# A change to a kernel

A Trainium2 kernel in raw Bass. Each change is traced through the code before it is run; then its result is given, and at the end why.

## The inputs

From the reference program:

~~~python
D_MODEL = 1024
BATCH = 1
SEQ = 512
DEPTH = 2
DEC_BATCH = 8
DEC_SEQ = 1
PAST_LEN = 1024
PAGE_SIZE = 128
N_A = DEPTH // 2
HEAD_DIM = 64
MIX_WIDTH = D_MODEL
MEM_HEADS = 4
MEM_WIDTH = MEM_HEADS * HEAD_DIM
SEQ_WIDTH = MIX_WIDTH - MEM_WIDTH
SSM_GROUP = 16
SSM_GROUPS = SEQ_WIDTH // SSM_GROUP
SSM_STATE = 64
FOX_HEADS = SEQ_WIDTH // HEAD_DIM
N_MEM = 256
D_FF = (11 * D_MODEL) // 4
CONV_W = 3
Q_BLOCK = 128
EPS = 1e-6
NEG_INF = -1e30
EIG_CLIP = -1e-4
ATTN_SCALE = HEAD_DIM ** -0.5
kernel_name = 's5_fox_yoco_decoder_step'
F32 = jnp.float32
~~~

The reference program's inputs, by name, type and shape:

~~~text
x_prompt: float32 [1, 512, 1024]
x_sample: float32 [8, 1, 1024]
state_ssm_re: float32 [1, 8, 48, 64]
state_ssm_im: float32 [1, 8, 48, 64]
cache_k: float32 [80, 128, 12, 64]
cache_v: float32 [80, 128, 12, 64]
cache_logf: float32 [80, 128, 12]
cache_mem_k: float32 [2, 8, 256, 4, 64]
cache_mem_v: float32 [2, 8, 256, 4, 64]
state_ffn_conv: float32 [2, 8, 2, 5632]
page_table: int32 [8, 8]
mem_prompt: float32 [1, 256, 1024]
w_in: float32 [2, 1024, 1024]
w_out: float32 [2, 1024, 1024]
norm_mix_pre: float32 [2, 1024]
norm_mix_post: float32 [2, 1024]
norm_ffn_pre: float32 [2, 1024]
norm_ffn_post: float32 [2, 1024]
mem_norm: float32 [2, 1024]
w_mem_kv: float32 [2, 1024, 512]
lam_re: float32 [1, 48, 64]
lam_im: float32 [1, 48, 64]
log_dt: float32 [1, 48]
b_re: float32 [1, 48, 64, 16]
b_im: float32 [1, 48, 64, 16]
c_re: float32 [1, 48, 16, 64]
c_im: float32 [1, 48, 16, 64]
d_skip: float32 [1, 768]
w_glu: float32 [1, 768, 768]
b_glu: float32 [1, 768]
kv_norm: float32 [1024]
w_kv: float32 [1024, 1548]
b_f: float32 [12]
w_up: float32 [2, 1024, 5632]
conv_w: float32 [2, 3, 5632]
conv_b: float32 [2, 5632]
w_down: float32 [2, 2816, 1024]
~~~

## The kernel

This version passes the check below. Parts that the changes do not touch are left out, as marked.

~~~python
import math
from contextlib import ExitStack
import numpy as np
import concourse.bass as bass
from concourse import mybir
F32 = mybir.dt.float32
F32R = mybir.dt.float32r
BF16 = mybir.dt.bfloat16
I32 = mybir.dt.int32
ALU = mybir.AluOpType
ACT = mybir.ActivationFunctionType
AX = mybir.AxisListType
P = 128
T = 512
NB = 8
NT = T + NB
# ... lines 17 to 22 left out
SEQW = 768
KS = SEQW // P
HEADS = 12
MEMH = 4
DH = 64
NMEM = 256
PAST = 1024
PAGE = 128
PAGES = PAST // PAGE
GROUPS, STATE, CH = 48, 64, 16
PAIRS = GROUPS // 2
CHUNK = 8
NCH = T // CHUNK
THIRDS = 3
TP = PAIRS // THIRDS
TG = GROUPS // THIRDS
# ... lines 39 to 47 left out
    def do(self, ins):
        self.n += 1
        ins.then_inc(self.step, 1)
        self.last = (self.step, self.n)
# ... lines 52 to 54 left out
    def mark(self, sem):
        self.sync()
        self.eng.sem_inc(sem, 1)
    def sync(self):
        self.eng.wait_ge(*self.last)
def phases():
    out = [("win0", KD, 8), ("memkv0", KD, 4), ("memkv1", KD, 4), ("glu", KS, 6), ("wout0", KD, 8)]
# ... lines 62 to 72 left out
def same_side(a):
    return [8 * (a // 2) + 2 * n + a % 2 for n in range(4)]
def misc_jobs():
    jobs = [("lam",), ("rows",), ("xsT",)] + [("xT", k) for k in range(KD)] + [("ms", "x0", 0), ("ms", "x0", 1)]
    jobs += [("memT", a) for a in range(4)] + [("conv", l, a) for l in range(2) for a in range(2)]
    jobs += [("cT", 0), ("ms_mem",)] + [("state", l, a) for l in range(2) for a in range(2)]
    jobs += [("h0", ri, a) for ri in range(2) for a in range(2)]
# ... lines 80 to 87 stand in the diff
    jobs += [("mq", 0, b) for b in range(TG // 4, NB)]
    for l in range(2):
        if l == 0:
            jobs += [("mmaxT", l), ("mmax", l), ("mden", l), ("mpv", l), ("mfin", l)]
        else:
            jobs += [("qrow", l, a) for a in range(2)] + [("q", b, a) for b in range(2) for a in range(2)]
            jobs += [("qrow", l, 2)]
            for m in range(12):
                jobs += [("kvtok", m), ("kvsamp", m)]
                jobs += [("logf",)] * (m == LOGF_AT) + [("dtot",), ("dc", 0)] * (m == DECAY_AT) + [("dc", 1)] * (m == DECAY_AT + 1)
                jobs += [("q", b, a) for b in Q_PANEL if Q_PANEL[b] == m for a in range(2)]
            jobs += [("mpv", l), ("fpv", PV_BESIDE), ("mfin", l), ("fpv", PV_BESIDE + 1)]
        jobs += [("ms", f"o{l}", 0), ("ms", f"o{l}", 1), ("ms", f"f{l}", 0), ("ms", f"f{l}", 1)]
        jobs += [("cout", l, a) for a in range(KF * 2 // 4)]
        jobs += [("ms", f"d{l}", 0), ("ms", f"d{l}", 1)]
        if l == 0:
            jobs += [("ms", "x1", 0), ("ms", "x1", 1)]
    jobs += [("yT", c, a) for c, a in TURNED_OUT]
    return {name: j for j, name in enumerate(jobs)}
# ... lines 107 to 111 left out
FOX_PAIRS = HEADS // 2
def score_banks(l):
    out = []
    for p in range(FOX_PAIRS if l else 0):
# ... lines 116 to 118 left out
    for p in range(FOX_PAIRS, FOX_PAIRS + MEMH // 2):
        out += [(p, ((e, 2 * a, 0, 256), (e, 2 * a + 1, 256, 256))) for e in range(2) for a in range(2)]
    return out
BANKS = [score_banks(l) for l in range(2)]
NBANKS = [len(b) for b in BANKS]
LAST = [{p: n for n, (p, _) in enumerate(b)} for b in BANKS]
# ... lines 125 to 131 stand in the diff
EXTRA = range(12, 16)
TURNED_PAGE = 16
LF_HEAD = 8
K_EARLY = 30
# ... lines 136 to 138 left out
SPLITS_KV = 6 * KD + 3 * KS
# ... lines 140 to 154 left out
def page_loads():
# ... lines 156 to 167 left out
    free.update({b: FIRST[1][FOX_PAIRS] - 1 for b in EXTRA})
# ... lines 169 to 177 left out
def pair_count(l, p):
    return p + MEMH // 2 if l else p - FOX_PAIRS
def stat_cols(units):
    u = sorted(2 * qi + e for e, qi, _, _ in units)
    return slice(u[0], u[-1] + 1, u[-1] - u[0] or 1)
# ... lines 183 to 185 left out
def page_buffer(n):
    return PAGE_BUFFER[n]
def page_use(n):
    return sum(b == page_buffer(n) for _, b in PAGE_LOADS[0:LOADED_AT[n] + 1])
# ... lines 190 to 196 stand in the diff
    jobs = []
    for n in range(STEPS[1]):
        jobs += [("q", b, a) for b in Q_STEP if Q_STEP[b] == n for a in range(2)]
        jobs += [("OT", 1, p) for p in LAST[1] if n == LAST[1][p] + 2]
        for i, at in enumerate(SOFT_AT):
            jobs += [("fmaxT", i)] * (n == at + 1) + [("fmax", i)] * (n == at + 2) + [("fden", i)] * (n == at + 4)
        jobs += [("fpv", b) for b in range(PV_BESIDE) if n == PV_AT[4 * b + 3] + 1]
        jobs += [("mq", 1, b) for b in MQ_AT.get(n, ())]
        jobs += [("mmaxT", 1)] * (n == MS_AT + 1) + [("mmax", 1)] * (n == MS_AT + 2) + [("mden", 1)] * (n == MS_AT + 4)
    return {name: j for j, name in enumerate(jobs)}
def program(nc, I, O):
# ... lines 208 to 210 left out
    with ctx:
# ... lines 212 to 226 left out
        stats_at = nc.sbuf_base
# ... lines 228 to 232 left out
        rstd_mem = sb("rstd_mem", [P, NMEM])
# ... lines 234 to 253 left out
        class Arena:
            def __init__(self, at, top):
                self.at, self.top = at, top
            def __call__(self, name, shape, dt=F32):
                size = (int(np.prod(shape[1:])) * 4 + 31) // 32 * 32
                assert self.at + size <= self.top, (name, self.at + size - self.top)
                t = nc.alloc_sbuf_tensor_at(name, shape, dt, offset=self.at)
                self.at += size
                return t
# ... lines 263 to 265 left out
        split = Arena(start, top)
# ... lines 267 to 271 left out
        rows = nc.alloc_sbuf_tensor_at("rows", [100, P], F32, offset=y_at)
        mem_sq = nc.alloc_sbuf_tensor_at("mem_sq", [P, KD, NMEM], F32, offset=y_at + 4 * 4 * NT)
        a = Arena(mem_kT_at, mem_tok_at + 4 * 2 * 512)
        crow = a("crow", [88, 4, P])
        srow = a("srow", [P, 2, 6, P])
        memT = nc.alloc_sbuf_tensor_at("memT", [P, KD, NMEM], F32, offset=mem_tok_at + 4 * 2 * 512)
        e = Arena(early, top)
        lam = e("lam", [P, P])
        hrow = e("hrow", [96, 2, 2, P])
        s5s = e("s5s", [P, 16, PAIRS])
        pw_r = e("pw_r", [P, PAIRS, CHUNK + 1])
# ... lines 283 to 288 stand in the diff
        bp_at = a.at
        x_tok = nc.alloc_sbuf_tensor_at("x_tok", [P, 4, D], F32, offset=bp_at)
        bp = a("bp", [P, 2, TP, CHUNK * CH])
        bp_end = a.at
        cp = [a("cp0", [P, 2, TP, (CHUNK + 1) * CH])]
        tables_at = a.at
        mem_in = nc.alloc_sbuf_tensor_at("mem_in", [P, 2, D], F32, offset=a.at)
        e_r = a("e_r", [P, PAIRS, NCH])
        e_i = a("e_i", [P, PAIRS, NCH])
        lrow = nc.alloc_sbuf_tensor_at("lrow", [P, P], F32, offset=a.at)
        dtrow = nc.alloc_sbuf_tensor_at("dtrow", [PAIRS, 2], F32, offset=a.at + 4 * P)
        e_tmp = a("e_tmp", [P, PAIRS * NCH // 4])
        xs_tok = nc.alloc_sbuf_tensor_at("xs_tok", [NB, D], F32, offset=a.at)
        tmp = [a("tmp0", [P, TP * (CHUNK + 1) * CH])]
        b = Arena(a.at, early)
        mem_x = [dict(hi=b("mem_hi0", [P, KD, NMEM], F32R), lo=b("mem_lo0", [P, KD, NMEM], F32R))]
        mem_v = b("mem_v", [P, 2, NMEM])
        decay = a("decay", [P, PAIRS, NCH])
        tmp += [a(f"tmp{n}", [P, TP * NCH]) for n in (1, 2)]
# ... lines 308 to 312 left out
        a = Arena(start, free)
        u = [a("u0", [P, TG, NCH + 2 * NB])]
        h0 = a("h0", [P, 2, NB, PAIRS])
        v = a("v", [P, 2, TP, NCH + NB])
        b = Arena(a.at, free)
        mem_x.append(dict(hi=b("mem_hi1", [P, KD, NMEM], F32R), lo=b("mem_lo1", [P, KD, NMEM], F32R)))
        toep = a("toep", [P, TG, P])
        yz = a("yz", [P, 2, NT])
        yb = a("yb", [P, TG, NB + NCH])
        hp = [a("hp0", [P, 2, TP, NB + 1 + NCH])]
        a = Arena(stats_at, stats_end)
        u.append(a("u1", [P, TG, NCH + 2 * NB]))
        hp.append(a("hp1", [P, 2, TP, NB + 1 + NCH]))
        a = Arena(weights_at, weights_end)
        bb.append(a("bb1", [P, 2, TP, CH]))
        cp.append(a("cp1", [P, 2, TP, (CHUNK + 1) * CH]))
        kern = a("kern", [CH, TG, P])
        bT = a("bT", [P, TP, 2, P])
        prob = [a(f"mprob{n}", [P, T]) for n in range(2)]
        heads = [dict(prob=prob, probT=[a("mprobT0", [P, T]), *probT], onorm=onorm)]
        a = Arena(free, top)
        gate = a("gate", [P, KS, NT])
# ... lines 335 to 343 stand in the diff
        uc = [a(f"uc{s}", [P, 2 + NT]) for s in range(2)]
        yc = [a(f"yc{s}", [P, NT]) for s in range(2)]
        hf = a("hf", [P, NT])
        sg = a("sg", [P, NT])
        crows = yc
        a = Arena(free, top)
        ytok = [a(f"ytok{c}", [P, D]) for c in range(5)]
        a = Arena(free, top)
# ... lines 352 to 355 left out
        lf = nc.alloc_sbuf_tensor_at("lf", [HEADS, 3, NT], F32, offset=kh_at + 4 * T * LF_HEAD)
# ... lines 357 to 365 left out
        a = Arena(mem_kT_at + 4 * 2 * NMEM, mem_kT_at + 4 * 2 * 2 * NMEM + 4 * 2 * 512)
# ... lines 367 to 369 left out
        a = Arena(keep, top)
        heads.append(dict(prob=[a(f"prob{s}", [P, T]) for s in range(2)],
                          probT=[a(f"probT{s}", [P, T]) for s in range(2)],
                          onorm=[nc.alloc_sbuf_tensor_at("onorm", [P, 4, 2, DH], F32, offset=logf_at)] * 2))
        kvq = nc.alloc_sbuf_tensor_at("kvq", [NB, SEQW // 2], F32, offset=newconv_at)
        mba = Arena(free, after_heads)
        mb1 = dict(v=mba("mv1", [P, NB, 2, NMEM]))
        mk1 = mba("mk1", [P, NB, 2, NMEM])
        mb1["k"] = [mk1[:, b] for b in range(NB)]
        extra = [mba(f"extra{n}", [P, SEQW]) for n in range(len(EXTRA))]
        mb1.update(prod=mba("mprod1", [P, 2, NMEM]), s_flat=mba("ms1", [P, 2 * NB * MEMH + 32]),
                   dst=mba("mdst1", [P, 8, NB * MEMH]), mask=a("mem_mask1", [P, NMEM]))
# ... lines 382 to 403 left out
        y_dram = nc.dram_tensor("y_scratch", [SEQW, NT], F32, kind="Internal").ap()
# ... lines 405 to 416 left out
        def s_(name):
            if name not in S:
                S[name] = sem(name)
            return S[name]
# ... lines 421 to 441 left out
        def full(eng, job):
            _, made, _, before = place(job)
            eng.wait_ge(made, before + 1)
# ... lines 445 to 453 left out
        def _(sp):
            stores = [0]
            def load(dst, src, sm, **kw):
                sp.dma_start(dst, src, **kw).then_inc(s_(sm), 16)
# ... lines 458 to 505 left out
            for l in range(2):
                taps = I["conv_w"][l].rearrange("t (f p) -> (t f) p", p=P)
                load(crow[:, 2 * l, :], taps[0:88, :], "conv_in")
                load(crow[0:44, 2 * l + 1, :], taps[88:132, :], "conv_in")
                load(crow[44:88, 2 * l + 1, :], I["conv_b"][l].rearrange("(f p) -> f p", p=P), "conv_in")
                st = I["state_ffn_conv"][l].rearrange("b t (f p) -> (b t f) p", p=P)
                load(srow[:, l, 0:5, :], st[0:640, :].rearrange("(r q) p -> q r p", q=P), "conv_in")
                load(srow[0:64, l, 5, :], st[640:704, :], "conv_in")
            bc_load(0)
            load(pages[:], I["page_table"].rearrange("(a b) p -> a (b p)", a=1), "pages_in")
            load(bf[:], I["b_f"].rearrange("(h a) -> h a", a=1), "bf_in")
            for ri, nm in enumerate(("state_ssm_re", "state_ssm_im")):
                st = I[nm][0].rearrange("b (j g) p -> (b j) (g p)", g=2)
                for half in range(2):
                    load(hrow[:, ri, half, :], st[96 * half:96 * half + 96, :], "h0_in")
            weights("win0", cols(I["w_in"][0]), start=4)
            mem_w = [cols(I["w_mem_kv"][l]) for l in range(2)]
            weights("memkv0", mem_w[0], stop=1)
            zs3 = z_dram.rearrange("(g c) n -> c g n", c=CH)
            ys3 = y_dram.rearrange("(g c) n -> c g n", c=CH)
            sp.wait_ge(s_("z_ready"), KS)
            for m in range(KS):
                sp.dma_start(z_dram[m * P:(m + 1) * P, :], y[:, m, :]).then_inc(s_("z_out"), 16)
            def u_load(t):
                g = slice(t * TG, t * TG + TG)
                for tau in range(CHUNK):
                    j = CHUNK - 1 - tau
                    load(u[t % 2][CH * tau:CH * tau + CH, :, NB:NB + NCH], zs3[:, g, j * NCH:(j + 1) * NCH], f"u_in{t % 2}")
                load(u[t % 2][P - CH:P, :, 0:NB], zs3[:, g, T:NT], f"u_in{t % 2}")
                load(u[t % 2][0:CH, :, NB + NCH:], zs3[:, g, T:NT], f"u_in{t % 2}")
            weights("memkv0", mem_w[0], start=1)
            weights("memkv1", mem_w[1], stop=1)
            sp.wait_ge(s_("z_out"), 16 * KS)
            sp.wait_ge(s_("u0_zero"), 1)
            u_load(0)
            weights("memkv1", mem_w[1], start=1)
            sp.wait_ge(s_("s5_zero"), 1)
            u_load(1)
            for l in range(2):
# ... lines 545 to 606 stand in the diff
                for a_ in conv_rows(m) if m >= 0 else ():
                    sp.wait_ge(s_("crows_ready"), 11 * l + a_ + 1)
                    c = slice(4 * P * a_, 4 * P * (a_ + 1))
                    for dst, r in ((O["prompt_ffn_conv"][l, 0][:, c], slice(0, 2)),
                                   (O["sample_ffn_conv"][l, :, 1, c], slice(2, 2 + NB))):
                        sp.dma_start(dst, crows[a_ % 2][r, 0:4 * P]).then_inc(s_(f"crows_out{a_ % 2}"), 16)
            def page_id(n):
                return sp.value_load(pages[0:1, bass.ds(n, 1)], min_val=0, max_val=I["cache_k"].shape[0] - 1)
            logf_flat = logf[:].rearrange("p b g h -> p (b g) h")
            def past_logf(n):
                load(logf_flat[:, bass.ds(n, 1), :],
                     I["cache_logf"][bass.ds(page_id(n), 1)].rearrange("a t h -> t a h"), "logf_in")
# ... lines 619 to 621 left out
            def ffn_weights(l):
# ... lines 623 to 625 left out
                for f in range(2):
                    wu = I["w_up"][l].rearrange("(k p) n -> p k n", p=P)
# ... lines 628 to 638 left out
                    weights(f"down{l}{f}", cols(I["w_down"][l], (f * KH * P, (f + 1) * KH * P)),
# ... lines 640 to 642 left out
                store(O["sample_ffn_conv"][l, :, 0, :], I["state_ffn_conv"][l, :, 1, :])
# ... lines 644 to 650 left out
            def page_load(n):
                before = page_before(n)
                b, late = page_buffer(n), n >= NB * PAGES and (before is None or before < NB * PAGES)
# ... lines 654 to 695 left out
            for n, _ in PAGE_LOADS[K_EARLY:]:
                if n == first_extra:
                    sp.wait_ge(s_("s_done"), BANK0[1] + FIRST[1][FOX_PAIRS])
# ... lines 699 to 717 left out
        def _(pool):
# ... lines 719 to 789 left out
            def mem_mask(m):
                own.do(pool.memset(m["mask"][:], 0.0))
                own.sync()
                for q in range(4):
                    v_ = m["mask"][32 * q:32 * q + MEMH, :].rearrange("p (h d) -> p h d", d=DH)
                    own.do(pool.affine_select(out=v_, in_=v_, compare_op=ALU.not_equal, fill=1.0, base=0,
                                              pattern=[[-1, MEMH], [0, DH]], channel_multiplier=1))
                    own.sync()
                own.mark(s_("blocks_set"))
            def s5_beside():
# ... lines 800 to 804 left out
                def input_matrix(t):
                    js = slice(t * TP, t * TP + TP)
                    pool.wait_ge(s_("bc_in"), 16 * 6 * (t + 1))
                    if t >= 2:
                        full(pool, ("K", t - 2, 3))
                    tv = e_tmp[:, 0:TP * CH].rearrange("p (j c) -> p j c", c=CH)
                    f_r, f_i = (s5s[:, n, js].unsqueeze(2).to_broadcast([P, TP, CH]) for n in (7, 8))
                    product(bb[t % 2][:, 0], bb[t % 2][:, 1], f_r, f_i, b_in[:, 0], b_in[:, 1], tv)
                    own.mark(s_("b_used"))
                def final_states(t):
                    js = slice(t * TP, t * TP + TP)
# ... lines 816 to 821 left out
                    for ri in range(2):
                        ptt(fT[:, ri, js, 1:], fT[:, ri, js, 1:], v[:, ri, :, NCH:], ALU.add)
                        own.do(pool.tensor_copy(fT[:, ri, js, 0:1], hp[t % 2][:, ri, :, NB + NCH:]))
                    own.mark(s_("hfin_made"))
                def add_z(t):
                    pool.wait_ge(s_("z_scaled"), 1)
# ... lines 828 to 833 stand in the diff
                    final_states(t)
                    if t:
                        add_z(t - 1)
                own.do(pool.memset(rowsel[:], 0.0))
                for n in range(6):
                    own.sync()
                    rows_ = slice(32 * n, 32 * n + 32) if n < 4 else slice(64 * (n - 4), 64 * (n - 4) + 64)
                    own.do(pool.memset(rowsel[rows_, n:n + 1], 1.0))
                own.sync()
                mem_mask(mb[0])
# ... lines 844 to 850 stand in the diff
                    if n % PAGES == 0:
                        pool.wait_ge(s_("qb_ready"), b + 1)
                    pool.wait_ge(s_(page_in(n)[0]), page_in(n)[1])
                    p = page_at(n)
                    own.tell(pool.tensor_tensor(p, p, qb[b % 2][:].rearrange("p (a d) -> p a d", a=2), ALU.mult),
                             s_("k_product"), n + 1)
            def diagonal():
# ... lines 858 to 867 left out
                mem_mask(mb[1])
# ... lines 869 to 913 left out
        def _(dve):
# ... lines 915 to 1079 left out
                evac(("qrow", 0, 1), qrow[0:NB, SEQW:D], bank(("qrow", 0, 1))[0:NB, 256:512])
                sync()
                mark(s_("qrow_ready"))
            def mem_sample(l, m, b):
# ... lines 1084 to 1093 stand in the diff
                                     ALU.add), s_("mk_used"), NB * l + b + 1)
                sync()
            def mem_max(l, m):
                sv = m["s_flat"][:, 0:2 * NB * MEMH]
                do(V.tensor_scalar(sv, sv, SCALE, None, ALU.mult, ALU.bypass))
                do(V.memset(m["s_flat"][:, 2 * NB * MEMH:], 0.0))
                sync()
                decode_max(m["s"], m["dst"], MEMH)
            def mem_masked(l, m):
                dve.wait_ge(s_("blocks_set"), 2 * l + 1)
                full(dve, ("mpv", l))
                freed(own, V.tensor_tensor(m["vm"], bank(("mpv", l))[:].rearrange("p (h d) -> p h d", h=2),
                                           m["mask"][:].unsqueeze(1).to_broadcast([P, 2, NMEM]), ALU.mult),
# ... lines 1107 to 1109 left out
            def mem_out(l, m):
                full(dve, ("mfin", l))
# ... lines 1112 to 1123 left out
            def decode_spread(st, H, jT, n, nb=NB):
                BH = nb * H
                mx, dg = st[:, 1, 0:BH], st[:, 2, 0:BH]
                full(dve, jT)
                freed(own, V.tensor_reduce(mx[0:BH, 0:1], bank(jT)[0:BH, 0:P], AX.X, ALU.max), jT)
                sync()
                tell(V.tensor_scalar(dg[0:BH, :], ident[0:BH, 0:BH], mx[0:BH, 0:1], None, ALU.mult, ALU.bypass),
                     s_("dmax2"), n)
            def decode_shift(s, H, pgs, jM, nb=NB):
                full(dve, jM)
                mb_ = bank(jM)[:, 0:nb * H].rearrange("p (b h) -> p b h", h=H).unsqueeze(2).to_broadcast([P, nb, pgs, H])
                freed(own, V.tensor_tensor(s, s, mb_, ALU.subtract), jM)
                sync()
                mark(s_("dexp_in"))
            def decode_sum(s, st, H, n, nb=NB):
                dve.wait_ge(s_("dexp"), n)
                do(V.tensor_reduce(st[:, 3, 0:nb * H].rearrange("p (b h) -> p b h", h=H),
                                   s.rearrange("p b g h -> p b h g"), AX.X, ALU.add))
                sync()
                mark(s_("dsum"))
# ... lines 1144 to 1162 left out
            def head_norm(l, p):
                dve.wait_ge(s_("o_summed"), BANK0[l] + LAST[l][p] + 1)
# ... lines 1165 to 1173 left out
            def head_lo(l, p):
                dve.wait_ge(s_("o_rounded"), pair_count(l, p) + 1)
                freed(own, V.tensor_tensor(x_lo[:, p, 0:T], bank(("OT", l, p))[:], x_hi[:, p, 0:T].bitcast(F32),
                                           ALU.subtract), ("OT", l, p))
# ... lines 1178 to 1265 left out
            for t in range(THIRDS):
# ... lines 1267 to 1281 left out
                if t >= 2:
                    full(dve, ("Y", t - 2, 3))
# ... lines 1284 to 1297 left out
                if t + 1 < THIRDS:
                    dve.wait_ge(s_("b_used"), t + 2)
                    full(dve, ("bT", t, 3))
                    s5_product(t + 1, bp, (0,), CHUNK, bb[(t + 1) % 2])
                    if t:
                        row_max(0, 6)
                        head_norm(0, FOX_PAIRS)
# ... lines 1305 to 1308 left out
                    if t:
                        full(dve, ("Y", t - 1, 3))
                    s5_product(t + 1, cp[(t + 1) % 2], (0, 1), CHUNK + 1, cT)
                    mark(s_("cp_ready"))
            head_norm(0, FOX_PAIRS + 1)
            for b in range(4):
                mem_sample(0, mb[0], b)
            for ri in range(2):
                full(dve, ("fin", ri))
                freed(own, V.tensor_copy(hout[:, ri].rearrange("p a n -> p (a n)"),
# ... lines 1319 to 1331 stand in the diff
                        (slice(0, T), time_order(y[:, k, :])), (slice(T, NT), y[:, k, T:NT]))):
                    h = x_hi[:, k, dst].bitcast(F32)
                    o = x_lo[:, k, dst]
                    if c == 0:
# ... lines 1336 to 1348 stand in the diff
                split_lo(m, gate[:, m, :], None)
            mem_out(0, mb[0])
            npost = [0]
            def post_norm(ph, add, name, l, stat_name, nxt, nl):
# ... lines 1353 to 1361 left out
                for i in range(2 * KD + 2):
# ... lines 1363 to 1365 left out
                    if i < 2 * KD:
                        n, k = steps[i]
                        c = slice(*HALF[n])
                        tell(V.scalar_tensor_tensor(y[:, k, c], y[:, k, c], gain(name, k, l), rstd[:, c], ALU.mult,
                                                    ALU.mult), s_("y_scaled"), done + i + 1)
                    if 1 <= i <= 2 * KD:
                        n, k = steps[i - 1]
                        c = slice(*HALF[n])
                        dve.wait_ge(s_("y_scaled"), done + i)
                        tell(V.tensor_tensor(x[:, k, c], x[:, k, c], y[:, k, c], ALU.add), s_("x_updated"), done + i)
                    if nxt is not None and i >= 2:
                        n, k = steps[i - 2]
                        c = slice(*HALF[n])
# ... lines 1379 to 1484 left out
            BH = NB * HEADS
# ... lines 1486 to 1710 left out
        def _(act):
            own = Own(act, act_step)
            do, tell, sync, mark = own.do, own.tell, own.sync, own.mark
            A = act
            stat = [0, 0, 0]
            def hi(kb, half_c, it=None):
# ... lines 1717 to 1724 left out
                A.activation(w_hi[slot][:, 0:kb, :], raw[slot][:, 0:kb, :], ACT.Copy).then_inc(hi_made, 1)
# ... lines 1726 to 1760 left out
            def read_bank(job, dst, src):
                full(act, job)
                freed(own, A.activation(dst, src, ACT.Copy), job)
# ... lines 1764 to 1790 left out
            for k in range(KD):
                act.wait_ge(s_("x_ready"), k + 1)
                split_hi(k, x[:, k, :], gain("mix_pre", k, 0))
                A.activation(y[:, k, :], x[:, k, :], ACT.Square).then_inc(s_("xsq_made"), 1)
# ... lines 1795 to 1810 left out
            for k in range(KD):
                A.activation(mem_sq[:, k, :], memT[:, k, :], ACT.Square).then_inc(s_("mem_sq_made"), 1)
# ... lines 1813 to 1830 left out
            for i in range(8):
# ... lines 1832 to 1835 left out
                if i >= 2:
                    mem_turned(i - 2)
                    if i == 2:
                        act.wait_ge(s_("z_out"), 16 * KS)
                    do(A.activation(y[:, i - 2, :], y[:, i - 2, :], ACT.Copy, scale=gain("dskip", i - 2)))
# ... lines 1841 to 1843 left out
            def make_decay():
                act.wait_ge(panel_done, PH["memkv0"][2] + 4)
                do(A.activation(decay[:, :, 0], s5s[:, 6, :], ACT.Copy, scale=0.0))
                tell(A.activation(decay[:, :, 1:], s5s[:, 6, :].unsqueeze(2).to_broadcast([P, PAIRS, NCH - 1]),
                                  ACT.Copy), s_("decay_ready"), 1)
            def soft(l, n):
# ... lines 1850 to 1854 left out
                for i, (e, qi, c, w) in enumerate(units):
                    u = 2 * qi + e
                    ins = A.activation(heads[l]["prob"][n % 2][:, c:c + w],
# ... lines 1858 to 1862 left out
            def copy_turned(l, n):
# ... lines 1864 to 1866 left out
                tell(A.activation(heads[l]["probT"][n % 2][:], t_bank[l][n % len(t_bank[l])][:], ACT.Copy),
                     s_("pt_ready"), BANK0[l] + n + 1)
            def head_hi(l, p):
                full(act, ("OT", l, p))
                tell(A.activation(x_hi[:, p, 0:T], bank(("OT", l, p))[:], ACT.Copy), s_("o_rounded"),
                     pair_count(l, p) + 1)
            def decode_exp(s, n):
                act.wait_ge(s_("dexp_in"), n)
                tell(A.activation(s, s, ACT.Exp), s_("dexp"), n)
            def read_y(t):
                if t:
                    act.wait_ge(s_("y_out"), 16 * 9 * t)
                for a_ in range(TG // 4):
# ... lines 1880 to 1891 stand in the diff
                for a_ in range(TP // 2):
                    read_bank(("bT", t, a_), bT[:, 2 * a_:2 * a_ + 2].rearrange("p j r n -> p (j r n)"),
                              bank(("bT", t, a_))[:, :])
                mark(s_("bT_ready"))
# ... lines 1896 to 1900 left out
                for a_ in range((TP + 2) // 3):
                    n = min(3, TP - 3 * a_)
                    full(act, ("V", t, a_))
                    src = bank(("V", t, a_))[:, 0:n * 2 * (NCH + NB)].rearrange("p (j r k) -> p j r k", r=2, k=NCH + NB)
# ... lines 1905 to 1914 stand in the diff
                elif t == 2:
                    soft(0, 7)
                for a_ in range(TG // 4):
                    if t and a_ == 0:
                        act.wait_ge(s_("toep_in"), 16 * CHUNK * t)
                    read_bank(("K", t, a_), kern[:, same_side(a_)[0]:same_side(a_)[-1] + 1:2, :],
                              bank(("K", t, a_))[0:CH, :].rearrange("p (g n) -> p g n", g=4))
# ... lines 1922 to 1929 left out
                if t + 1 < THIRDS:
                    c_copy(t + 1)
                if t == 0:
                    copy_turned(0, 2)
                elif t == 1:
                    for n in range(3, 6):
# ... lines 1936 to 1945 stand in the diff
            hi(kb, base)
            hi(kb, base + 1)
# ... lines 1948 to 1964 stand in the diff
                                  bias=gain("bglu", m)), panel_read, q + 1)
            for m in range(KS):
                act.wait_ge(s_("gated"), m + 1)
                split_hi(m, gate[:, m, :])
            ny = [0]
            def square_half(ph, m, n):
                c = slice(*HALF[n])
# ... lines 1972 to 1975 left out
                A.activation(sq[:, m % 2, c], y[:, m, c], ACT.Square).then_inc(s_("sq_last"), 1)
            def run_to_norm(ph, name, started=True):
# ... lines 1978 to 1982 left out
                with act.Fori(0, 3) as it:
                    for half in range(2):
# ... lines 1985 to 1987 left out
                        A.activation(sq[:, half, :], y[:, bass.ds(it * 2 + half, 1), :].rearrange("p a t -> p (a t)"),
                                     ACT.Square).then_inc(s_("sq_made"), 1)
                stat[0] += 6
                do(A.activation(root_warm[:], eps[:], ACT.Sqrt))
# ... lines 1992 to 1998 left out
            def post(ph, stats, name, nxt, nl):
                kb, n, base, after = PH[ph]
                for i, (half, k) in by_half():
# ... lines 2002 to 2004 left out
                    A.activation(y[:, k, c], x[:, k, c], ACT.Square).then_inc(s_("xsq_made"), 1)
# ... lines 2006 to 2015 left out
            def ffn(l):
                for f in range(2):
                    base = PH[f"up{l}{f}"][2]
                    done = 22 * l + 11 * f
                    def work(it, half):
# ... lines 2021 to 2030 left out
                        if half == 1:
                            act.wait_ge(s_("conv_made"), it * 2 + (2 * done + 1))
                            A.activation(sg[:], yc[0][:], ACT.Silu).then_inc(s_("silu_made"), 1)
# ... lines 2034 to 2115 left out
        def _(pe):
# ... lines 2117 to 2133 left out
            def all_read(frees, jobs):
                for n, free_ in enumerate(frees):
                    pe.wait_ge(free_, (jobs - n + len(frees) - 1) // len(frees))
# ... lines 2137 to 2191 left out
            def last_pair(name, rhs, stats):
                kb, n, base, _ = PH[name]
                for b_, (c0, c1) in enumerate(HALF):
                    for p_ in range(2):
                        q = base + n - 2 + p_
                        slot = q % 2
                        def part(k, n_):
# ... lines 2199 to 2358 left out
            def y_sums(t, between=None):
                pe.wait_ge(s_("toep_in"), 16 * CHUNK * (t + 1))
                pe.wait_ge(s_("hp_ready"), t + 1)
                for a_ in range(0, TG // 4, 2):
                    if between is not None:
                        between(a_)
                    o = [take(("Y", t, a_ + e)) for e in range(2)]
                    for n in range(4):
                        gs = [same_side(a_ + e)[n] for e in range(2)]
                        cs = slice(n * W, (n + 1) * W)
                        for ri in range(2):
                            for c in range(2):
                                m = slice(STATE * c, STATE * c + STATE)
                                for e, g in enumerate(gs):
                                    r = slice(STATE * e, STATE * e + STATE)
                                    pe.matmul(o[e][m, cs], cp[t % 2][r, ri, g // 2, CH + STATE * c:CH + STATE * (c + 1)],
                                              hp[t % 2][r, ri, g // 2, 0:W], start=(ri == 0), stop=False)
                        for e, g in enumerate(gs):
                            for c in range(2):
                                m = slice(STATE * c, STATE * c + STATE)
                                ins = pe.matmul(o[e][m, cs], toep[:, g, m], u[t % 2][:, g, 0:W], start=False, stop=True)
                            if n == 3:
                                give(ins, ("Y", t, a_ + e))
            def fin_turns():
                pe.wait_ge(s_("hfin_made"), THIRDS)
# ... lines 2384 to 2390 left out
            def decode_turn(jT, st, BH, n):
                pe.wait_ge(s_("dmax1"), n)
                give(turn(take(jT)[0:BH, 0:P], st[:, 0, 0:BH], P), jT)
# ... lines 2394 to 2458 left out
            def head_sums(l, n):
# ... lines 2460 to 2463 left out
                for e, qi, c, w in units:
                    u = 2 * qi + e
                    for kc in range(w // P):
                        v_ = (vtok[:, kc, 2 * p + e, 0:DH] if p < FOX_PAIRS else
                              mem_tok[:, l, kc, 256 + (2 * (p - FOX_PAIRS) + e) * DH:][:, 0:DH])
                        for half in range(2):
                            r = slice(DH * half, DH * half + DH)
# ... lines 2471 to 2480 left out
            BM = NB * MEMH
# ... lines 2482 to 2488 left out
            for t in range(THIRDS):
                pe.wait_ge(s_("bp_ready"), t + 1)
                for a_ in range(TP // 2):
                    job = ("bT", t, a_)
# ... lines 2493 to 2498 left out
                for a_ in range((TP + 2) // 3):
                    job = ("V", t, a_)
                    o = take(job)
                    for n in range(min(3, TP - 3 * a_)):
                        j = 3 * a_ + n
                        for ri in range(2):
                            for e in range(2):
                                r = slice(STATE * e, STATE * e + STATE)
# ... lines 2507 to 2515 stand in the diff
                pe.wait_ge(s_("cp_ready"), t + 1)
                for a_ in range(0, TG // 4, 2):
                    o = [take(("K", t, a_ + e)) for e in range(2)]
                    for n in range(4):
                        for ri in range(2):
                            for e in range(2):
                                g = same_side(a_ + e)[n]
                                r = slice(STATE * e, STATE * e + STATE)
                                ins = pe.matmul(o[e][0:CH, n * P:n * P + P], bb[t % 2][r, ri, g // 2, :],
# ... lines 2525 to 2529 left out
                    q_rows(0, 1, (6, 7))
                    head_step(0, 0)
                    head_step(0, 1)
                if t + 1 < THIRDS:
# ... lines 2534 to 2560 stand in the diff
            def wout0_split(k):
                if k < KS:
                    x_split(k)
# ... lines 2564 to 2566 left out
            nsplit[0] += KS
# ... lines 2568 to 2610 left out
            BH = NB * HEADS
# ... lines 2612 to 2667 left out
            def pv(i):
# ... lines 2669 to 2681 left out
                for g in gs:
                    pe.wait_ge(s_(page_in(at + g)[0]), page_in(at + g)[1])
# ... lines 2684 to 2785 left out
    arrays, ins, outs = {}, {}, {}
# ... lines 2787 to 2789 left out
        ins[name] = nc.dram_tensor(f"in_{name}", a.shape, mybir.dt.from_np(a.dtype), kind="ExternalInput").ap()
# ... lines 2791 to 2795 left out
~~~

## The check

Each version is built for the chip and then run in the instruction-level simulator with its race detector on. The run must end, and the outputs must be finite and agree with the reference within bounds. A version can fail by a data race, a semaphore race, a deadlock, NaN or inf, wrong values, a read of memory that it has not written, or a refusal by the build. The simulator fills memory that was never written with NaN and refuses most reads of bytes that still belong to an earlier tile.

## Change 1, to the kernel above

~~~diff
--- before.py
+++ after.py
@@ -80,8 +80,9 @@
     jobs += [("memtok", l, m) for l in range(2) for m in range(4)]
     for t in range(THIRDS):
         jobs += [*[("bT", t, a) for a in range(TP // 2)], *[("V", t, a) for a in range((TP + 2) // 3)]]
-        jobs += [("Y", t - 1, a) for a in range(TG // 4) if t]
+        jobs += [("Y", 0, a) for a in range(TG // 4) if t == 1]
         jobs += [("K", t, a) for a in range(TG // 4)] + [("qrow", 0, 1)] * (t == 0) + [("cT", t + 1)] * (t + 1 < THIRDS)
+        jobs += [("Y", 1, a) for a in range(TG // 4) if t == 1]
     for a in range(0, TG // 4, 2):
         jobs += [("mq", 0, a + b) for b in range(2)] + [("Y", THIRDS - 1, a + e) for e in range(2)]
     jobs += [("fin", ri) for ri in range(2)] + [("OT", 0, p) for p in LAST[0]]
@@ -125,7 +126,6 @@
 FIRST = [{p: n for n, (p, _) in reversed(list(enumerate(b)))} for b in BANKS]
 STEPS = [n + 3 for n in NBANKS]
 BANK0 = (0, NBANKS[0])
-MK = 6
 MK_EARLY = 4
 AREAS = range(4, 10)
 KV_PAGE, QB_PAGE = 10, 11
@@ -190,7 +190,7 @@
 def page_in(n):
     b = page_buffer(n)
     i = b - QB_PAGE
-    return (f"page_in{b}", 16 * page_use(n)) if i < 0 else (f"mkpage_in{i}", 16 * (page_use(n) + len(range(i, NB, MK))))
+    return (f"page_in{b}", 16 * page_use(n)) if i < 0 else (f"mkpage_in{i}", 16 * (page_use(n) + 2 * (i < NB // 2)))
 def page_before(n):
     return next((i for i, b in PAGE_LOADS[LOADED_AT[n] - 1::-1] if b == page_buffer(n)), None) if LOADED_AT[n] else None
 def fox_jobs():
@@ -283,6 +283,7 @@
         pw_i = e("pw_i", [P, PAIRS, CHUNK + 1])
         a = Arena(free, early)
         b_in = a("b_in", [P, 2, TP, CH])
+        c_in_at = a.at
         c_in = a("c_in", [P, 2, 2, 2, STATE])
         cT = a("cT", [P, 2, TP, CH])
         bb = [a("bb0", [P, 2, TP, CH])]
@@ -335,9 +336,11 @@
         a = Arena(tables_at, tables_end)
         mb = [dict(v=a("mv0", [P, NB, 2, NMEM]), prod=a("mprod0", [P, 2, NMEM]), s_flat=a("ms0", [P, 2 * NB * MEMH + 32]),
                    dst=a("mdst0", [P, 8, NB * MEMH]), mask=a("mem_mask0", [P, NMEM]), vm=a("mvm0", [P, 2, NMEM])[:])]
-        late = [a(f"mk0_{n}", [P, 2, NMEM]) for n in range(MK_EARLY, MK)]
+        late = [a(f"mk0_{n}", [P, 2, NMEM]) for n in range(6, NB)]
         a = Arena(bp_at, bp_end)
-        mb[0]["k"] = [a(f"mk0_{n}", [P, 2, NMEM]) for n in range(MK_EARLY)] + late
+        mb[0]["k"] = [a(f"mk0_{n}", [P, 2, NMEM]) for n in range(MK_EARLY)]
+        a = Arena(c_in_at, bp_at)
+        mb[0]["k"] += [a(f"mk0_{n}", [P, 2, NMEM]) for n in range(MK_EARLY, 6)] + late
         a = Arena(free, top)
         h_hi = a("h_hi", [P, KH, NT], F32R)
         h_lo = a("h_lo", [P, KH, NT], F32R)
@@ -545,62 +548,69 @@
                 sp.wait_ge(s_("memtok_ready"), 4 * (l + 1))
                 for nm, c in (("prompt_mem_k", 0), ("prompt_mem_v", 256)):
                     store(O[nm][l, 0].rearrange("(c p) h d -> p c (h d)", p=P), mem_tok[:, l, :, c:c + 256])
-            def y_store(t):
-                g = slice(t * TG, t * TG + TG)
-                sp.wait_ge(s_("yb_ready"), 4 * (t + 1))
+            def y_store(t, part=(0, TG)):
+                g, own_g = slice(t * TG + part[0], t * TG + part[1]), slice(*part)
+                sp.wait_ge(s_("yb_ready"), 4 * t + part[1] * 4 // TG)
                 for i in range(CHUNK):
                     sp.dma_start(ys3[:, g, i * NCH:(i + 1) * NCH],
-                                 yb[CH * i:CH * i + CH, :, NB:]).then_inc(s_("y_out"), 16)
-                sp.dma_start(ys3[:, g, T:NT], yb[0:CH, :, 0:NB]).then_inc(s_("y_out"), 16)
+                                 yb[CH * i:CH * i + CH, own_g, NB:]).then_inc(s_("y_out"), 16)
+                sp.dma_start(ys3[:, g, T:NT], yb[0:CH, own_g, 0:NB]).then_inc(s_("y_out"), 16)
             def y_return(t):
                 sp.wait_ge(s_("y_out"), 16 * 9 * (t + 1))
                 if t:
                     sp.wait_ge(s_("yz_used"), t)
                 load(yz[:], y_dram[t * TG * CH:(t + 1) * TG * CH, :].rearrange("(m p) n -> p m n", p=P), "yz_in")
+            def y_return_tile(m):
+                sp.wait_ge(s_("y_out"), 16 * 9 * (THIRDS + m))
+                if m == 0:
+                    sp.wait_ge(s_("yz_used"), THIRDS - 1)
+                load(yz[:, m, :], y_dram[(2 * THIRDS - 2 + m) * P:(2 * THIRDS - 1 + m) * P, :], "yz_in")
             def mem_v(l, m):
                 load(m["v"][:].rearrange("p b c n -> p (b c) n"),
                      I["cache_mem_v"][l].rearrange("b (c p) h d -> p (b c) (h d)", p=P), "mv_in")
             def mem_k(b):
-                if b >= MK:
-                    sp.wait_ge(s_("mk_used"), b - MK + 1)
-                load(mb[0]["k"][b % MK][:], I["cache_mem_k"][0, b].rearrange("(c p) h d -> p c (h d)", p=P),
-                     f"mkpage_in{b % MK}")
+                load(mb[0]["k"][b][:], I["cache_mem_k"][0, b].rearrange("(c p) h d -> p c (h d)", p=P),
+                     f"mkpage_in{b // 2}")
             for t in range(THIRDS):
                 if t + 1 < THIRDS:
                     sp.wait_ge(s_("b_used"), t + 1)
                     sp.wait_ge(s_("cT_made"), t + 1)
                     bc_load(t + 1)
-                if t:
-                    full(sp, ("Y", t - 1, 3))
-                    if t + 1 < THIRDS:
-                        u_load(t + 1)
-                    y_store(t - 1)
+                if t == 1:
+                    full(sp, ("Y", 0, 3))
+                    y_store(0)
+                elif t == 2:
+                    y_return(0)
+                    full(sp, ("Y", 1, 3))
+                    y_store(1)
+                    full(sp, ("bT", 2, 3))
+                    for b in range(MK_EARLY + 1):
+                        mem_k(b)
+                    y_return(1)
                 sp.wait_ge(s_("s5_zero"), 2)
                 sp.wait_ge(s_("kern_ready"), 4 * (t + 1))
                 for tau in range(CHUNK):
                     load(toep[CH * tau:CH * tau + CH, :, (CHUNK - 1 - tau) * CH:P],
                          kern[:, :, 0:(tau + 1) * CH], "toep_in")
-                if t == THIRDS - 1:
-                    for b in range(MK_EARLY):
-                        mem_k(b)
-                if t:
-                    y_return(t - 1)
+                if t == 1:
+                    u_load(2)
+            mem_k(MK_EARLY + 1)
             sp.wait_ge(s_("hfin_made"), THIRDS)
             sp.wait_ge(s_("toep_in"), 16 * CHUNK * THIRDS)
             weights("glu", cols(I["w_glu"][0]), stop=2)
-            for b in range(MK_EARLY, MK):
+            for b in range(MK_EARLY + 2, NB):
                 mem_k(b)
             mem_v(0, mb[0])
-            y_store(THIRDS - 1)
-            y_return(THIRDS - 1)
+            y_store(THIRDS - 1, (0, TG // 2))
+            y_store(THIRDS - 1, (TG // 2, TG))
+            for m in range(2):
+                y_return_tile(m)
             sp.wait_ge(s_("hout_ready"), 2)
             for ri, (pn, sn) in enumerate((("prompt_ssm_re", "sample_ssm_re"), ("prompt_ssm_im", "sample_ssm_im"))):
                 store(O[pn][0, 0].rearrange("(j g) p -> j (g p)", g=2), hout[0:24, ri, 0, :])
                 so = O[sn][0].rearrange("b (j g) p -> (b j) (g p)", g=2)
                 store(so[0:84, :], hout[24:108, ri, 0, :])
                 store(so[84:192, :], hout[:, ri, 1, :])
-            for b in range(MK, NB):
-                mem_k(b)
             weights("glu", cols(I["w_glu"][0]), start=2)
             weights("wout0", cols(I["w_out"][0]))
             def conv_out(l, m):
@@ -828,6 +838,11 @@
                     pool.wait_ge(s_("yz_in"), 16 * (t + 1))
                     own.do(pool.tensor_tensor(y[:, 2 * t:2 * t + 2, :], y[:, 2 * t:2 * t + 2, :], yz[:], ALU.add))
                     own.mark(s_("yz_used"))
+                def add_z_tile(m):
+                    k = 2 * THIRDS - 2 + m
+                    pool.wait_ge(s_("yz_in"), 16 * (THIRDS + m))
+                    own.do(pool.tensor_tensor(y[:, k, :], y[:, k, :], yz[:, m, :], ALU.add))
+                    own.mark(s_("yz_used"))
                 for t in range(THIRDS):
                     if t + 1 < THIRDS:
                         input_matrix(t + 1)
@@ -844,7 +859,8 @@
                 kb, _, base, _ = PH["glu"]
                 for i in range(2):
                     lo(base + i, (base + i) % 2, kb)
-                add_z(THIRDS - 1)
+                for m in range(2):
+                    add_z_tile(m)
             def k_products(first, stop):
                 for n in range(first, stop):
                     b = n // PAGES
@@ -1084,10 +1100,10 @@
                 if l:
                     dve.wait_ge(s_("mk1_in"), 16)
                 else:
-                    dve.wait_ge(s_(f"mkpage_in{b % MK}"), 16 * (b // MK + 1))
+                    dve.wait_ge(s_(f"mkpage_in{b // 2}"), 32)
                 full(dve, ("mq", l, b))
                 q_b = bank(("mq", l, b))[:, 0:256].unsqueeze(1).to_broadcast([P, 2, 256])
-                ins = V.tensor_tensor(m["prod"][:], m["k"][b if l else b % MK][:], q_b, ALU.mult)
+                ins = V.tensor_tensor(m["prod"][:], m["k"][b][:], q_b, ALU.mult)
                 freed(own, ins, ("mq", l, b))
                 sync()
                 tell(V.tensor_reduce(m["s"][:, b], m["prod"][:].rearrange("p c (h d) -> p c h d", d=DH), AX.X,
@@ -1319,13 +1335,15 @@
                                          bank(("fin", ri))[0:108, 0:256]), ("fin", ri))
                 sync()
                 mark(s_("hout_ready"))
-            for b in range(4, NB):
-                mem_sample(0, mb[0], b)
-                if b in (5, 6):
-                    head_lo(0, FOX_PAIRS + b - 5)
-            mem_max(0, mb[0])
-            dve.wait_ge(s_("yz_used"), THIRDS)
+            for p in LAST[0]:
+                head_lo(0, p)
             for k in range(KS):
+                if k == KS - 2:
+                    mem_sample(0, mb[0], 4)
+                    mem_sample(0, mb[0], 5)
+                    dve.wait_ge(s_("yz_used"), THIRDS)
+                elif k == KS - 1:
+                    dve.wait_ge(s_("yz_used"), THIRDS + 1)
                 stat[1] += 2
                 dve.wait_ge(s_("xhi_made"), stat[1])
                 for c, (dst, srcv) in enumerate((
@@ -1336,13 +1354,18 @@
                         h = h.rearrange("p (k j) -> p k j", j=CHUNK)
                         o = o.rearrange("p (k j) -> p k j", j=CHUNK)
                     tell(V.tensor_tensor(o, srcv, h, ALU.subtract), s_("xlo_made"), stat[1] - 1 + c)
-                if k == 0:
-                    decode_spread(mb[0]["dst"], MEMH, ("mmaxT", 0), 1)
-            decode_shift(mb[0]["s"], MEMH, 2, ("mmax", 0))
-            decode_sum(mb[0]["s"], mb[0]["dst"], MEMH, 1)
+            for b in range(6, NB):
+                mem_sample(0, mb[0], b)
+            mem_max(0, mb[0])
             for m in range(KS):
                 gate_of(m)
                 if m == 0:
+                    decode_spread(mb[0]["dst"], MEMH, ("mmaxT", 0), 1)
+                elif m == 1:
+                    decode_shift(mb[0]["s"], MEMH, 2, ("mmax", 0))
+                elif m == 2:
+                    decode_sum(mb[0]["s"], mb[0]["dst"], MEMH, 1)
+                elif m == 3:
                     decode_scale(mb[0]["s"], mb[0]["dst"], MEMH, 2, ("mden", 0), 1)
             mem_masked(0, mb[0])
             for m in range(KS):
@@ -1880,12 +1903,9 @@
                     read_bank(("Y", t, a_), yb[:, same_side(a_)[0]:same_side(a_)[-1] + 1:2, :],
                               bank(("Y", t, a_))[:, 0:4 * (NB + NCH)].rearrange("p (g n) -> p g n", g=4))
                     mark(s_("yb_ready"))
-            def gelu(t):
-                act.wait_ge(s_("yz_used"), t + 1)
-                for m in range(2):
-                    k = 2 * t + m
-                    do(A.activation(y[:, k, :], y[:, k, :], ACT.Gelu_apprx_tanh))
-                sync()
+            def gelu(k):
+                act.wait_ge(s_("yz_used"), k // 2 + 1 if k < KS - 1 else THIRDS + 1)
+                do(A.activation(y[:, k, :], y[:, k, :], ACT.Gelu_apprx_tanh))
             for t in range(THIRDS):
                 if t:
                     full(act, ("V", t - 1, 2))
@@ -1905,10 +1925,8 @@
                     do(A.activation(v[:, 0, 3 * a_:3 * a_ + n], src[:, :, 0, :], ACT.Copy))
                     freed(own, A.activation(v[:, 1, 3 * a_:3 * a_ + n], src[:, :, 1, :], ACT.Copy), ("V", t, a_))
                 mark(s_("v_ready"))
-                if t >= 2:
-                    gelu(t - 2)
-                if t:
-                    read_y(t - 1)
+                if t == 1:
+                    read_y(0)
                 if t == 0:
                     soft(0, 0)
                     soft(0, 1)
@@ -1936,10 +1954,13 @@
                         copy_turned(0, n)
                         if n < 5:
                             soft(0, n + 2)
+                    read_y(1)
             kb, n_, base, _ = PH["glu"]
             copy_turned(0, 6)
             copy_turned(0, 7)
-            gelu(1)
+            for k in range(KS - 2):
+                gelu(k)
+            sync()
             read_y(THIRDS - 1)
             for p in LAST[0]:
                 head_hi(0, p)
@@ -1948,17 +1969,18 @@
             def glu_in(k):
                 split_hi(k, y[:, k, 0:T].rearrange("p (j k) -> p k j", j=CHUNK), None, slice(0, T))
                 split_hi(k, y[:, k, T:NT], None, slice(T, NT))
-            for t in range(THIRDS):
-                if t == THIRDS - 1:
-                    gelu(t)
-                glu_in(2 * t)
-                glu_in(2 * t + 1)
-            decode_exp(mb[0]["s"], 1)
+            for k in range(KS):
+                if k >= KS - 2:
+                    gelu(k)
+                    sync()
+                glu_in(k)
             for m in range(KS):
                 q = base + m
                 hi(kb if m + 2 < KS else KD, q + 2)
+                if m == 3:
+                    decode_exp(mb[0]["s"], 1)
                 act.wait_ge(panel_done, q + 1)
-                if m == 2:
+                if m == 0:
                     act.wait_ge(s_("mk_used"), NB)
                 do(A.activation(gate[:, m, 0:264], big[2 * (q % 2)][:, 0:264], ACT.Sigmoid, bias=gain("bglu", m)))
                 tell(A.activation(gate[:, m, 264:NT], big[2 * (q % 2) + 1][:, 0:256], ACT.Sigmoid,
@@ -2507,9 +2529,9 @@
                                 ins = pe.matmul(o[r, (2 * n + ri) * W:(2 * n + ri + 1) * W], bT[:, j, ri, r],
                                                 u[t % 2][:, 2 * j + e, NB:], start=True, stop=True)
                     give(ins, job)
-                if t:
-                    y_sums(t - 1)
-                else:
+                if t == 1:
+                    y_sums(0)
+                elif t == 0:
                     pe.wait_ge(panel_read, PH["memkv1"][2] + 4)
                     scores(0, 0)
                     scores(0, 1)
@@ -2534,27 +2556,31 @@
                     c_turn(t + 1)
                 for n in ((2,), (3, 4, 5), (6, 7, 8))[t]:
                     head_step(0, n)
+                if t == 1:
+                    y_sums(1)
             pe.wait_ge(s_("qrow_ready"), 1)
             def two_queries(a_):
                 for b in range(2):
                     mem_query(0, a_ + b)
-            y_sums(THIRDS - 1, two_queries)
+            two_queries(0)
+            y_sums(THIRDS - 1, lambda a_: two_queries(a_) if a_ else None)
             fin_turns()
             for p in LAST[0]:
                 head_turn(0, p)
             for b in range(TG // 4, NB):
                 mem_query(0, b)
             dst = mb[0]["dst"]
-            decode_turn(("mmaxT", 0), dst, BM, 1)
             kb, n_, base, _ = PH["glu"]
             for m in range(KS):
                 product(base + m, (base + m) % 2, kb, xs_, HALF,
                         (lambda k: pe.wait_ge(s_("xlo_made"), nsplit[0] + 2 * k + 2)) if m == 0 else None)
-                if m == 0:
+                if m == 1:
+                    decode_turn(("mmaxT", 0), dst, BM, 1)
+                elif m == 2:
                     decode_max(("mmax", 0), dst, BM, 1)
-                elif m == 1:
+                elif m == 3:
                     decode_total(("mden", 0), dst, BM, 1)
-                elif m == 3:
+                elif m == 4:
                     mem_sums(0, mb[0])
             mem_gather(0, mb[0])
             nsplit[0] += 2 * KS
~~~

### Trace

1. The hunks in order.
- `misc_jobs`: the Y(1) jobs move from before K(2) to after cT(2). This changes PSUM bank rotation.
- `MK` goes. `page_in` now adds `2 * (i < NB // 2)` loads on `mkpage_in{i}`.
- `c_in_at`: mk0_4 and mk0_5 move onto c_in/cT/bb0, and mk0_6 and mk0_7 take the late area.
- SP: `y_store` takes a part. `y_return_tile` is new (y_out, yz_in, yz). `mem_k` uses `mkpage_in{b // 2}`. u_load(2), y_store(1) and y_return move.
- Pool: `add_z_tile`, on y, yz, yz_in and yz_used.
- DVE: memory samples, head_lo and decode pieces are reordered, with waits on yz_used 3 and 4.
- ACT: gelu runs per tile, read_y(1) comes early, and decode_exp and the mk_used wait move.
- PE: y_sums(1) runs at the end of t=1, and decode turns run one or two panels later.

2. Is the job order equal to PE's take order? In t=1, PE takes bT(1), V(1), Y(0), K(1), cT(2), then head steps and Y(1). The list gives bT/V(1), Y(0), K(1), cT(2), Y(1). In t=2 it takes bT, V, K. The tail starts with `two_queries(0)`, then Y(2,0), Y(2,1), `two_queries(2)`, Y(2,2), Y(2,3), matching the list. This closes.

3. Do the memory key buffers overlap live data? One is 2*256*4 = 2048 bytes. c_in is 512*4 = 2048, and cT and bb0 are 2*8*16*4 = 1024 each. So mk0_4 is exactly c_in, and mk0_5 is cT plus bb0, ending at bp_at. bp is 2*8*128*4 = 8192, four buffers.
mem_k(0..4) waits for `full(sp, ("bT", 2, 3))`. That job follows cT(2) on PE, whose matmuls complete in order, so the c_in reads and bp reads are over. mem_k(5) comes after `kern_ready` 12: K(2) has read bb[0], and it followed cp_ready 3, so DVE has read cT. This closes.

4. gate is 6*520*4 = 12480 bytes from `free`, and b_in, c_in, cT, bb0 and bp span 13312, so gate lies over the mk buffers. ACT writes gate after `act.wait_ge(s_("mk_used"), NB)`, now at m == 0. DVE runs samples 6 and 7 before gate_of(0) and needs no gate for them. No cycle appears.

5. `mkpage_in{b // 2}`: two loads share one semaphore. The only wait in mem_sample is 32, the sum of both, so no partial count is used. Pages on i = 0..3 start from 32, agreeing with `2 * (i < NB // 2)`, and i >= 4 starts from 0. This closes.

6. The toep and u moves. SP at t=1 waits for Y(0,3) before writing toep. At t=2 it waits for Y(1,3), which is PE's last use of toep for third 1. u_load(2) writes u[0] after Y(0,3). read_y(1) waits for y_out 144, issued in SP's t=1. y_sums(1) waits for toep_in 256, from the t=1 loads after kern_ready 8. No cycle is visible.

7. The decode chain in the gate panels. DVE m=1 shift needs PE decode_max, after product 2. ACT exp at m=3 needs that shift. DVE m=2 sum needs the exp. PE decode_total after product 3 needs the sum, and DVE m=3 scale needs mden. Each is reached before its waiter blocks the producer, as far as printed lines show.

8. The split y store. With TG = 16, part (0,8) waits for yb_ready 8 + 8*4//16 = 10, and part (8,16) waits for 12. same_side(0) and same_side(1) give groups 0..7, same_side(2) and same_side(3) give 8..15. Data readiness is right.
The y_out counts are 144 after third 0, 288 after third 1, 432 after nine more DMAs and 576 after the last nine.

9. Question: does the wait for 432 identify the first half? The issue order is:
`y_store(THIRDS - 1, (0, TG // 2))`
`y_store(THIRDS - 1, (TG // 2, TG))`
then y_return_tile(0) with `sp.wait_ge(s_("y_out"), 16 * 9 * (THIRDS + m))`, which is 432.
By then all eighteen DMAs may be in flight, adding up to 288 to the 288 before. Any mixture worth 144 satisfies the wait. The only thing between the two halves is the wait on yb_ready 12, which ACT satisfies without any first-half completion.
The Trainium skill's DMA page ("DMA: Bandwidth & Descriptors") states that completion is not FIFO per issuing engine and that two DMAs in flight sharing one semaphore can fill each other's count. So 432 does not show that y_dram rows of tile 4 have landed, and the load into yz[:, 0] may read before them. The earlier thirds differ: y_return(0) waits for 144 before y_store(1) is issued, and y_return(1) waits for 288 before the last stores are issued.

10. The same fault on yz_in. y_return_tile(0) and y_return_tile(1) each add 16, with the second gated only by y_out 576, not by the first load's completion. Pool's add_z_tile(0) waits for `16 * (THIRDS + m)` = 48, which partial increments from both loads can fill (32 + up to 32). The older y_return(1) waited for yz_used 1, so its load never overlapped the one before it.

11. Ranking. The y_out wait is met first and stands in program order whatever the schedule, and the yz_in wait follows. Both are intermediate counts met by different increments. The DRAM read against the store is a consequence, so a race detector may name it as data instead. No certain deadlock, space or value fault was found ahead of it. The forecast is a semaphore race on y_out, with the data race as the alternative label.

Verdict before the run: it fails with a semaphore race (chance of passing: 12 in 100).

### Result

The version failed with a semaphore race.

~~~text
SemaphoreRace: SP (I-396) waits for semaphore $146 y_out >= 432, which can be met by SP (I-376) (incremented it to 304), SP (I-377) (incremented it to 320), SP (I-378) (incremented it to 336), SP (I-379) (incremented it to 352), SP (I-380) (incremented it to 368), SP (I-381) (incremented it to 384), SP (I-382) (incremented it to 400), SP (I-383) (incremented it to 416), SP (I-384) (incremented it to 432) and also by SP (I-386) (incremented it to 448), SP (I-387) (incremented it to 464), SP (I-388) (incremented it to 480), SP (I-389) (incremented it to 496), SP (I-390) (incremented it to 512), SP (I-391) (incremented it to 528), SP (I-392) (incremented it to 544), SP (I-393) (incremented it to 560), SP (I-394) (incremented it to 576): on hardware the wait may pass after either.
~~~

## Trying a fix

Steps 9 and 10 found it. I-376 to I-384 are the nine stores of the first half, 304 to 432; I-386 to I-394, 448 to 576, are issued before I-396 waits for 432. One repair is to issue those nine after that wait, and tile 1's yz_in load after yz_in 48. Ordering within SP needs no new semaphore.

~~~diff
--- before.py
+++ after.py
@@ -565,4 +565,6 @@
                 if m == 0:
                     sp.wait_ge(s_("yz_used"), THIRDS - 1)
+                else:
+                    sp.wait_ge(s_("yz_in"), 16 * (THIRDS + m - 1))
                 load(yz[:, m, :], y_dram[(2 * THIRDS - 2 + m) * P:(2 * THIRDS - 1 + m) * P, :], "yz_in")
             def mem_v(l, m):
@@ -602,7 +604,6 @@
                 mem_k(b)
             mem_v(0, mb[0])
-            y_store(THIRDS - 1, (0, TG // 2))
-            y_store(THIRDS - 1, (TG // 2, TG))
             for m in range(2):
+                y_store(THIRDS - 1, (m * TG // 2, (m + 1) * TG // 2))
                 y_return_tile(m)
             sp.wait_ge(s_("hout_ready"), 2)
~~~

The second nine stores now follow SP's wait for y_out 432, and tile 1's load follows its wait for yz_in 48, so neither count can be filled by later DMAs. Totals stay 576 and 64. The waits before the second store need only the first half's DMAs and yz_used 2, which need nothing from it, so no cycle shows. The main risk is a fault in the moved memory samples, decode pieces or left-out lines that the first message hid. Chance of passing: 75 in 100.

The patched version failed with a data race.

~~~text
RaceCondition: Single-core race (core 0)
WRITE(x_lo_50) without proper synchronization with prior op WRITE(yz_93) that updates yz_in to 48, but this WRITE only waited on yz_in >= 32. The prior op is SDMA packets on HWDGE queue of SP (qSPDynamicHW) engines 0,1,2,3,4,5,6,7,8,9,10,11,12,13,14,15 (#169 on engine 0).
Prior Instruction I-387 :  SP DMACopy wait:S[yz_used]>=2 out=[dt.float32@yz_93_set:[[1040, 128], [1, 520]]] in=[dt.float32@y_scratch_set+266240:[[520, 128], [1, 520]]] queue=qSPDynamicHW mode=Copy oob_is_err=True cce_op=AluOpType.bypass single_packet=False ant_dge_precooked=True  update:S[yz_in]+=16
Current Instruction I-4551 : DVE TensorTensor wait:S[xhi_made]>=12 out=[dt.float32r@x_lo_50_set+520:[[4160, 128], [1, 512]]] in=[dt.float32@y_set+520:[[4160, 128], [1, 64], [64, 8]], dt.float32@x_hi_49_set+520:[[4160, 128], [1, 512]]] op=AluOpType.subtract  update:S[xlo_made]++1
~~~

### A second try, on top of the first

The semaphore race is gone; a hazard it hid shows. I-387 loads yz[:, 0] and raises yz_in to 48. I-4551 is DVE's split at k == 1: x_lo starts at element 520, xhi_made 12. The message shows that these bytes overlap. Change 1 moved the wait for yz_used from before the loop to k == KS - 2. From `start`, u0, h0, v and toep take 19456 bytes, yz 4160, yb 4608. If, as is likely, x_hi and x_lo (16640 each) lie there in turn, tiles 1 and 2 overlap yz[:, 0], tiles 2 and 3 yz[:, 1], and tiles 3 to 5 yb. So k == 1 needs yz_used 3, and k == 2 onward yz_used 4, which implies y_out 576. Tile 0 stays early, with samples 4 and 5 before the first wait.

~~~diff
--- before.py
+++ after.py
@@ -1340,9 +1340,9 @@
                 head_lo(0, p)
             for k in range(KS):
-                if k == KS - 2:
+                if k == 1:
                     mem_sample(0, mb[0], 4)
                     mem_sample(0, mb[0], 5)
                     dve.wait_ge(s_("yz_used"), THIRDS)
-                elif k == KS - 1:
+                elif k == 2:
                     dve.wait_ge(s_("yz_used"), THIRDS + 1)
                 stat[1] += 2
~~~

Pool reaches yz_used 3 and 4 after reading yz[:, 0] and yz[:, 1], and the second count follows every y_store. The tile writes then follow all uses of the bytes they share. Pool, SP and ACT need no x_lo tile to reach those counts, as far as printed lines show, and samples 4 and 5 need only earlier loads and queries, so no deadlock is expected. No count changes. What remains is an overlap in left-out layout or a further hidden race. Chance of passing: 77 in 100.

The patched version passed the check.

The run confirms both patches together: the reordered stores and loads, and the earlier yz_used waits; neither is proven alone, nor was it run on a chip. The patch cures both races but adds more order than needed: the second half's stores now wait for the first's to land, giving up that overlap. The later waits also take back part of the change: only tile 0 is still split ahead of both of DVE's `yz_used` waits. "need only the first half's DMAs and yz_used 2" leaves out the wait for yb_ready 12 inside `y_store`. The wait at k == 2 rests on a guessed layout.

## Why change 1 failed

The deciding rule is that an intermediate count on a semaphore shared by two batches of DMAs in flight together shows neither batch complete; only the full total does. The first message gives it, and the Trainium skill's DMA page, "DMA: Bandwidth & Descriptors", supports it: completion is not FIFO per issuing engine. A chip could thus load rows from `y_dram` before they land and pass wrong values to gelu (not run).

In the starting kernel one `y_store` of nine DMAs preceded each `y_return` wait, and that wait came before the next `y_store`, so the count was a full total.

The second rule is that a wait for one buffer's last reader also guards the waiting engine's later writes to its bytes through any other tile laid over them. Before the change, DVE waited for `yz_used` ahead of the whole split loop, so no write to `x_lo` in it could meet a load into `yz`.

The trace in hindsight. The forecast of a semaphore race on y_out was right, and step 9 decided it. Step 10's second doubt follows from the printed lines: the two tile loads on yz_in could overlap while Pool waited for the first one's count. The first message does not mention it, and the patched version lacks it, since SP waits for the first load. The trace looked at the key buffers and the gate for overlaps, but not at `x_lo` over `yz`, which the change exposed by moving a DVE wait that step 1 lists. Step 7 rested partly on left-out lines, as it said. The first failing result alone settles neither that step nor the buffer reuse in steps 3 and 4; the patched version keeps both and passed the same check, which is support within that check.

To carry over. When one batch of DMAs is split so that its first part can be consumed early, check whether the later part's increments are ordered after the first part's wait or after the increments that it counts. If neither holds, an intermediate count on a shared semaphore does not show that the first part has landed: give each part its own semaphore, or supply one of those two orders, and the same holds for each load that follows. When a wait is moved into a loop, check what the iterations ahead of it write, including bytes shared with another buffer.
